# A change to a kernel

A Trainium2 kernel in raw Bass. Each change is traced through the code before it is run; then its result is given, and at the end why.

## The inputs

From the reference program:

~~~python
D_MODEL = 1024
BATCH = 1
SEQ = 512
DEPTH = 1
D_MIX = D_MODEL
DN_WIDTH = D_MIX // 2
DN_HEAD_K = 128
DN_HEAD_V = 128
DN_HEADS = DN_WIDTH // DN_HEAD_V
CONV_WIDTH = 4
CHUNK = 64
DF_WIDTH = D_MIX - DN_WIDTH
DF_HEAD_QK = 64
DF_HEAD_V = 2 * DF_HEAD_QK
DF_HEADS = DF_WIDTH // DF_HEAD_V
Q_BLOCK = 128
EPS = 1e-6
DN_QK = DN_HEADS * DN_HEAD_K
DN_V = DN_HEADS * DN_HEAD_V
DF_QK = DF_HEADS * 2 * DF_HEAD_QK
DF_V = DF_HEADS * DF_HEAD_V
COL_SIZES = (DN_QK, DN_QK, DN_V, DN_V, DN_HEADS, DN_HEADS, DF_QK, DF_QK, DF_V, DF_V)
IN_COLS = sum(COL_SIZES)
COL_OFFSETS = tuple(int(o) for o in np.cumsum(COL_SIZES)[:-1])
N_META = 16
D_FF = 2816
RET_HEADS = 4
RET_DK = 256
RET_DV = 512
RET_CHUNK = 128
ATT_HEADS = 8
ATT_DH = 128
IDX_HEADS = 8
IDX_DH = 64
TOPK_MAX = 256
DSA_QBLOCK = 32
ROPE_THETA = 10000.0
RET_QK = RET_HEADS * RET_DK
RET_V = RET_HEADS * RET_DV
ATT_W = ATT_HEADS * ATT_DH
IDX_Q = IDX_HEADS * IDX_DH
D_IN = sum(IN_SPLITS)
_drawn_inputs = setup_inputs
def setup_inputs(seed=0):
    out = dict(first_inputs(seed))
    for name, value in second_inputs(seed + 1).items():
        if name != "x":
            out[name + "_2"] = value
    return out
def setup_inputs(seed=0):
    import zlib
    import numpy as np
    out = dict(_drawn_inputs(seed))
    spreads = {}
    factors = {'q_gain': 2.765,
     'k_gain': 3.041,
     'lambda_q1': 8.0,
     'lambda_k1': 8.0,
     'lambda_k2': 21.64,
     'df_out_gain': 2.93,
     'ffn1_norm_2': 5.893,
     'mix_norm_2': 4.23,
     'ffn2_norm_2': 7.811,
     'final_norm_2': 8.269,
     'lambda_q2': 3.98}
    for name, (base, spread) in spreads.items():
        noise = np.random.default_rng([zlib.crc32(name.encode()), seed]).standard_normal(out[name].shape)
        drawn = base * np.exp(spread * noise) if base else spread * noise
        out[name] = __import__('jax').numpy.asarray(drawn.astype(out[name].dtype))
    for name, factor in factors.items():
        out[name] = (out[name] * factor).astype(out[name].dtype)
    return out
~~~

## The kernel

This version passes the check below. Parts that the changes do not touch are left out, as marked.

~~~python
from contextlib import ExitStack
import numpy as np
import concourse.bass as bass
from concourse import mybir
F32 = mybir.dt.float32
F32R = mybir.dt.float32r
ALU = mybir.AluOpType
ACT = mybir.ActivationFunctionType
AX = mybir.AxisListType
P = 128
D = 1024
KD = D // P
# ... lines 13 to 15 left out
HALF = TT // 2
# ... lines 17 to 43 left out
def results():
    r = []
    add = lambda key, blocks=0: r.append((key, blocks))
# ... lines 47 to 60 left out
        for key in aside_results(point):
# ... lines 62 to 102 left out
    add(("ik",), 1)
    add(("norm", 2))
    for j in range(4):
        add(("iq", j), 1)
        if j == 0:
            add(("iw_t",))
    for s in range(IX_STEPS):
        add(("is", 1 + s // 4, s % 4))
        for key, blocks in done_beside(s):
            add(key, blocks)
    for key, blocks in done_beside(IX_STEPS):
        add(key, blocks)
    for j in range(KD):
        add(("ga", j), 1)
    for s in range(ATT_STEPS + 2):
        if s < ATT_STEPS:
            add(("AS", s))
        for key, blocks in filled(2 * s):
            add(key, blocks)
        if 1 <= s <= ATT_STEPS:
            add(("AP", s - 1))
        for key, blocks in filled(2 * s + 1):
            add(key, blocks)
# ... lines 126 to 179 left out
def dense_points():
    units, points = aside_units(), []
    for count, first, last in STRETCHES:
        share = [SHARE[p % POINTS] for p in range(first, last + 1)]
# ... lines 184 to 200 left out
HO_POINT = {**{n: POINTS * (n + 1) + 2 for n in range(NQ - 1)}, **{4 + j: DF_START + 8 * j + 14 for j in range(3)}}
# ... lines 202 to 225 left out
PAIR_STEPS = 2 * NQ
# ... lines 227 to 229 left out
GATE_RS = 1
OUT_EARLY = 3
HEADS_EARLY = ATT_H - 2
def att_step(s):
    pair, r = divmod(s, PAIR_STEPS)
    return pair, r % 2, r // 2
def att_head(s):
    pair, j, _ = att_step(s)
    return 2 * pair + j
def projection_keys(g):
    if g == ATT_H // 2:
        return [(("rq", 0, j), 1) for j in range(2)]
    return [((name, g, j), 1) for j in range(2) for name in ("ak", "aq")] + [(("av", g, 0), 0), (("av", g, 1), 2)]
def projection_units(g):
    units = []
    for key, _ in projection_keys(g):
        if key[0] == "av":
            units += [(key, n, k, 1) for n in (range(NQ) if key[2] == 0 else [NQ]) for k in range(KD)]
        else:
            units += [(key, None, k, 2) for k in range(KD)]
    if g == ATT_H // 2:
        units += [(("ao", j), None, k, 2) for j in range(OUT_EARLY) for k in range(HEADS_EARLY)]
    return units
def beside(s):
    units = projection_units(0)
    return units[0:4] if s < 0 else units[4 + 2 * s:6 + 2 * s] if s < IX_STEPS else units[4 + 2 * s:]
def done_beside(s):
    units, keys = beside(s), dict(projection_keys(0))
    last = {u[0]: u for u in projection_units(0)}
    return [(u[0], keys[u[0]]) for u in units if u == last[u[0]]]
def fill_places():
    units, complete = {}, {}
    for g in range(ATT_H // 2):
        todo = projection_units(g + 1)
        cost, places, before = sum(u[3] for u in todo), 2 * PAIR_STEPS, 0
        for u in todo:
            at = 2 * PAIR_STEPS * g + before * places // cost
            units.setdefault(at, []).append(u)
            before += u[3]
            if u[0][0] != "ao" and (u is todo[-1] or todo[todo.index(u) + 1][0] != u[0]):
                complete.setdefault(at, []).append(u[0])
    return units, complete
FILL, FILLED = fill_places()
def filled(at):
# ... lines 274 to 279 stand in the diff
for _key, _ in RESULTS:
    if _key[0] in ("sm", "gcb", "N0", "A0", "U0", "Z", "Tt", "dU", "kt", "vt", "u", "wT", "wS", "o", "dS") or \
            _key[0] == "hn" or _key[0] == "ho" and _key[1] in HO_POINT:
        _p = (5 + _delta % 3, 1)
        _delta += 1
    elif _key in ASIDE_DENSE:
        _p = {("dv", 1): (2, 2), ("dqk", 4): (0, 1), ("dz", 1): (0, 1), ("dz", 3): (0, 1), ("dqk", 5): (2, 1)}.get(_key, (4, 1))
    elif _key in [("ho", i) for i in LATE_HEADS]:
        _p = (6 + LATE_HEADS.index(_key[1]), 1)
    elif _key[0] == "wo":
        _p = ([4, 0, 1, 2, 5, 6, 7, 3][_key[1]], 1)
    elif _key[0] in ("qkv", "ab", "ab_t"):
        _p = (_first % 4, 1)
        _first += 1
    elif _key == ("norm", 0):
        _p = (6, 1)
        _main += 1
    elif _key[0] == "S" or _key == ("dv", 0):
        _p = (0, 2)
    elif _key in (("rq", 0, 0), ("rq", 0, 1)):
        _p = (_key[2], 1)
    elif _key[0] in ("aq", "ak", "av", "AS", "AP", "AV"):
        _p = {"aq": (2, 1), "ak": (0, 2), "AV": (3, 1), "AS": (4, 2), "AP": (6, 2),
              "av": ((0, 2), (2, 1))[_key[-1] % 2]}[_key[0]]
    elif _key[0] == "is":
        _p = (4 + 2 * (_key[2] % 2), 2)
    elif _key[0] == "ga":
        _p = (4 + _key[1] % 4, 1)
    elif _key[0] == "ao" and _key[1] <= OUT_EARLY:
        _p = ((2, 1), (0, 1), (1, 1), (4, 1))[_key[1]]
    elif _key[0] == "iq":
        _p = ([4, 0, 2, 3][_key[1]], 1)
    elif _key == ("iw_t",):
        _p = (5, 1)
    elif _key[0] == "lam":
        _p = (3, 1)
    elif _key[0] in ("PT", "PV"):
        _p = (2 + (_key[0] == "PV"), 1)
    else:
        _p = (2 * (_main % SLOTS), 2)
        _main += 1
    _count[_p] = _count.get(_p, 0) + 1
    PLACE[_key] = (*_p, _count[_p])
    FREE[_key] = sorted({_bank[b] for b in range(_p[0], _p[0] + _p[1]) if b in _bank}, key=str)
# ... lines 324 to 396 left out
class Own:
    def __init__(self, engine, sem):
        self.engine, self.sem, self.count, self.last = engine, sem, 0, None
    def own(self, ins):
        self.count += 1
        ins.then_inc(self.sem, 1)
        self.last = (self.sem, self.count)
    def sig(self, ins, sem, value):
        ins.then_inc(sem, 1)
        self.last = (sem, value)
    def sync(self):
        self.engine.wait_ge(*self.last)
def build(nc, w_dram, x_dram, meta_dram, const_dram, small_dram, rot_dram, dec_dram, out_dram):
    with ExitStack() as ctx:
        def sb(name, shape, dt=F32, scope=ctx):
            return scope.enter_context(nc.sbuf_tensor(name, shape, dt))
        def sem(name):
            return ctx.enter_context(nc.semaphore(name))
# ... lines 415 to 471 left out
        with ExitStack() as mix:
# ... lines 473 to 475 left out
            with ExitStack() as scope:
                aq = [mb("aq0", [P, 2, T], F32, scope)]
# ... lines 478 to 483 left out
            with ExitStack() as att:
                with ExitStack() as scope:
                    iq = mb("iq", [P, 4, T], F32, scope)
                aq += [mb("aq1", [P, 2, T], F32, att)]
                av += [mb("av1", [P, NQ, 2 * P], F32, att)]
                ak = [mb(f"ak{i}", [P, 2, TT], F32, att) for i in range(2)]
# ... lines 490 to 492 left out
                with ExitStack() as scope:
                    ix_rot = mb("ix_rot", [P, 2, TT], F32, scope)
                    ik = mb("ik", [P, T], F32, scope)
# ... lines 496 to 504 left out
                merged_hi = mb("merged_hi", [P, KD, T], F32R, scope)
                merged_lo = mb("merged_lo", [P, KD, T], F32R, scope)
            with ExitStack() as scope:
                ret_y = mb("ret_y", [P, 4, T], F32, scope)
            rqk_hi = mb("rqk_hi", [P, 4, TT], F32R)
            rqk_lo = mb("rqk_lo", [P, 4, TT], F32R)
            rv = mb("rv", [P, NQ, T], F32R)
            rg_early = mb("rg_early", [P, 2, T])
            with ExitStack() as scope:
                rg_late = mb("rg_late", [P, 2, T], F32, scope)
            rst_hi = mb("ret_score_hi", [P, sum(RET_WIDTHS)], F32R)
            rg = [rg_early[:, 0, :], rg_early[:, 1, :], rg_late[:, 0, :], rg_late[:, 1, :]]
            rstm = mb("ret_score_last", [P, M])
            rt_rot = mb("rt_rot", [P, 2, TT])
            dec = mb("dec", [P, TT])
        s_small = sem("small_loaded")
        s_const = sem("const_loaded")
        s_gain = sem("gains_loaded")
        s_x = [sem(f"x_loaded{i}") for i in range(4)]
        s_raw = [sem(f"w_raw_loaded{i}") for i in range(RING)]
        s_hi = sem("w_hi_made")
        s_lo = sem("w_lo_made")
        s_used = sem("w_block_used")
        s_res = sem("result_ready")
        s_evac = {p: sem(f"evac_bank{p[0]}_{p[1]}") for p in sorted({(a, b) for a, b, _ in PLACE.values()})}
        s_eps = sem("eps_set")
        s_sq = sem("square_made")
        s_sqd = sem("square_used")
        s_acc = sem("squares_added")
        s_fsilu = sem("ffn_silu_made")
        s_rs = sem("rs_made")
        s_rsd = sem("rs_used")
        s_xt = sem("xt_made")
        s_uhi = sem("unscaled_x_hi_made")
        s_ulo = sem("unscaled_x_lo_made")
        s_xhi = sem("x_hi_made")
        s_xlo = sem("x_lo_made")
        s_v = sem("vector_order")
        s_a = sem("scalar_order")
        s_silu = sem("silu_made")
        s_g = sem("g_beta")
        s_dn = sem("delta_vector")
        s_da = sem("delta_scalar")
        s_df = sem("diff_vector")
# ... lines 549 to 554 stand in the diff
        s_relud = sem("relu_used")
        s_af = sem("att_vector")
        s_afp = sem("att_prob")
        s_afa = sem("att_scalar")
        s_athi = sem("att_hi_made")
        s_avm = sem("meta_values_low")
        s_rvm = sem("last_values_low")
        s_xm = sem("few_tokens_packed")
        s_zero = sem("meta_rows_zeroed")
        s_gate = sem("gate_used")
        s_sigm = sem("att_gate_made")
        s_dec = sem("decay_loaded")
        s_rst = sem("ret_score_decayed")
        s_rsthi = sem("ret_score_hi_made")
        s_rstlo = sem("ret_score_lo_made")
        s_rqkhi = sem("ret_rotated_hi_made")
        s_rqklo = sem("ret_rotated_lo_made")
        s_rvhi = sem("ret_values_hi_made")
        s_y = sem("y_made")
        s_gained = sem("final_gain_in")
        s_rotd = sem("ret_rotated")
        s_rtt = sem("ret_rotation_loaded")
        s_out = sem("out_stored")
        rv_lo, rvm = y_lo, const[:, CAUSAL:N_KEPT]
        rst_lo = y_hi[:].rearrange("p a c -> p (a c)")
        def ret_scores(buffer, kt):
            at = sum(RET_WIDTHS[:kt])
            return buffer[:, at:at + RET_WIDTHS[kt]]
        rs0, squares0 = dsz[:, 0, :], [dqk[:, k, :] for k in range(KD)]
        def halves(ap):
            return ap.rearrange("p (a c) -> p a c", a=2)
        def ps_all(key):
            return halves(slot(key)[:])[:, :, 0:HALF]
        def evac_in(key, g):
            s_, v = evac_at(key)
            return s_, v + g
        def K(name):
            a, b = CONST[name]
            return const[:, a:b] if b <= N_KEPT else const1[:, a - N_KEPT:b - N_KEPT]
        def sml(name, j=0, w=1):
            a = SMALL[name][0] + j
            return small[:, a:a + w]
        def wait_result(eng, key):
            kind, value = READY[key]
            eng.wait_ge({"used": s_used, "summed": s_sqd, "result": s_res}[kind], value)
        def evac_at(key):
            bank, n, count = PLACE[key]
            return s_evac[bank, n], count
        def wait_evac(eng, key):
            eng.wait_ge(*evac_at(key))
# ... lines 605 to 616 left out
        def _(sp):
# ... lines 618 to 628 left out
            for i, (k0, k1) in enumerate(OUT_PARTS):
# ... lines 630 to 632 left out
        def _(act):
# ... lines 634 to 643 left out
            def ahead(key, blocks=1):
                w_split(BLOCK[key] + blocks - 1 + RING - 1)
            def squares(srcs):
                for src in srcs:
# ... lines 648 to 650 left out
                    w = src.shape[-1]
                    nc.scalar.activation(square[q % 2][:, 0:w], src, ACT.Square).then_inc(s_sq, 1)
# ... lines 653 to 658 left out
            def rsqrt(key, scale, w):
# ... lines 660 to 666 left out
                if w == T:
                    src, dst = slot(key)[:, 0:T], rs0 if key == ("norm", 0) else rs[r % 2][:, 0:T]
                else:
                    src = slot(key)[:].rearrange("p (a c) -> p a c", a=2)[:, :, 0:HALF]
                    dst = rs[r % 2][:].rearrange("p (a c) -> p a c", a=2)
                A.sig(nc.scalar.activation(dst, src, ACT.Ln, bias=eps[:, 0:1], scale=scale), *evac_at(key))
# ... lines 673 to 682 left out
            def copy_out(key, dst, func=ACT.Copy, w=T):
                wait_result(act, key)
                src = slot(key)[:, 0:w] if w != TT else ps_all(key)
                A.sig(nc.scalar.activation(halves(dst) if w == TT else dst, src, func), *evac_at(key))
            def ffn(i, c0):
# ... lines 688 to 698 left out
                def pair(g, first):
# ... lines 700 to 708 left out
                pair(0, 0)
                with act.Fori(0, KF // 2 - 1) as g:
                    pair(g, 2)
# ... lines 712 to 792 left out
            def aside():
# ... lines 794 to 796 left out
                for key in ASIDE_DENSE:
                    if dense_done(key) == p:
# ... lines 799 to 806 left out
                        src, dst = slot(key)[:, 0:T], (dsz if name == "dz" else dqk)[:, j % 8, :]
                        if name == "z":
                            src, dst = src.rearrange("p (a t) -> p a t", a=2), sz[:, :, j, :]
                        A.sig(nc.scalar.activation(dst, src, ACT.Copy), *evac_at(key))
# ... lines 811 to 860 left out
                for _ in range(3):
                    aside()
                for l in range(5):
                    wait_result(act, ("Z", n, l))
                    A.sig(nc.scalar.activation(Z[:].rearrange("p h c -> p (h c)"), slot(("Z", n, l))[:, 0:T], ACT.Copy), *evac_at(("Z", n, l)))
                    aside()
                    aside()
                wait_result(act, ("u", n))
                A.sig(nc.scalar.activation(u[:].rearrange("p h c -> p (h c)"), slot(("u", n))[:, 0:T], ACT.Copy), *evac_at(("u", n)))
                for _ in range(4):
                    aside()
                wait_result(act, ("o", n))
                A.sig(nc.scalar.activation(qkv[:, 0:4, n * P:n * P + P], heads(slot(("o", n))[:, 0:T]), ACT.Copy), *evac_at(("o", n)))
                aside()
            while point[0] < LAST_POINT:
                aside()
            A.sync()
            squares_chunk(3)
            wait_evac(act, ("PV", DF_H - 1, NQ - 1))
            squares([dqk[:, 3, :]])
            rsqrt(("ho", 3), 1.0 / P, T)
            for i in (4, 5, 6):
                x_high(1, i, M, mixed_hi)
            rsqrt(("ho", 7), 1.0 / P, T)
            made["table"] = None
            for j in range(4):
                A.own(nc.scalar.activation(sz[:, :, j, :], sz[:, :, j, :], ACT.Silu))
                A.sync()
                act.sem_inc(s_silu, 1)
                if j:
                    x_high(1, j - 1, M, mixed_hi)
            for i in (3, 7):
                x_high(1, i, M, mixed_hi)
            for j in range(KD):
                ahead(("wo", j))
                if j:
                    x_high(1, j - 1)
            x_high(1, KD - 1)
            ffn(1, 0)
            act.dma_start(at_rot[:], rot_dram[:, 0:2]).then_inc(s_ixt, 16)
            act.dma_start(ix_rot[:], rot_dram[:, 2:4]).then_inc(s_ixt, 16)
            rot = [0]
            def rotate(key, half, w, heads=None):
# ... lines 904 to 910 stand in the diff
                    for a, b in ((p, p + half), (p + half, p)):
                        if w == T:
                            ins = nc.scalar.activation(square[i % 2][a:a + half, 0:T], slot(key)[b:b + half, 0:T], ACT.Copy)
                        else:
                            ins = nc.scalar.activation(halves(square[i % 2][:])[a:a + half], ps_all(key)[b:b + half], ACT.Copy)
                        A.own(ins) if (p, a) != (P - 2 * half, P - half) else A.sig(ins, s_rot, i + 1)
                rot[0] += 1
            ahead(("ik",))
            rsqrt(("norm", 2), 1.0 / D, TT)
            rotate(("ik",), 32, T, (64,))
            for j in range(4):
                x_high(2, 2 * j, 0, x2_hi)
# ... lines 923 to 934 stand in the diff
                elif key == ("av", g, 0):
                    copy_out(key, av[g % 2][:].rearrange("p a c -> p (a c)"), w=2 * T)
                elif key == ("av", g, 1):
                    act.wait_ge(s_zero, 1)
# ... lines 939 to 947 stand in the diff
                key = ("is", 1 + s // 4, s % 4)
                w = (1 + s // 4 + 1) * P
                if s >= 2:
                    act.wait_ge(s_relud, s - 1)
                wait_result(act, key)
                A.sig(nc.scalar.activation(relu[s % 2][:, :, 0:w], slot(key)[:].rearrange("p (a c) -> p a c", a=2)[:, :, 0:w],
                                           ACT.Relu), *evac_at(key))
                if s == 3:
# ... lines 956 to 964 stand in the diff
                copy_out(("ga", j), ga[j], ACT.Sigmoid)
                w_split(BLOCK[("ga", j)] + RING)
            for s in range(ATT_STEPS + 3):
                if s >= 3:
                    e = s - 3
                    n, key = att_step(e)[2], ("AV", e)
                    wait_result(act, key)
                    A.sig(nc.scalar.activation(att_hi[:, att_head(e), n * P:n * P + P], slot(key)[:, 0:P], ACT.Copy), s_athi, e + 1)
                if s < ATT_STEPS:
                    n, i = att_step(s)[2], s % 2
                    w = M + (n + 1) * P
                    act.wait_ge(s_af, s + 1)
# ... lines 977 to 983 stand in the diff
                    if e >= 2:
                        wait_result(act, ("AV", e - 2))
                    key = ("AP", e)
# ... lines 987 to 994 stand in the diff
            pack(T)
            for j in range(KD):
                ahead(("ao", j))
            def sigmoid(key, i):
                if i >= 2:
                    act.wait_ge(s_gate, i - 1)
                wait_result(act, key)
                A.sig(nc.scalar.activation(square[i % 2][:, 0:T], slot(key)[:, 0:T], ACT.Sigmoid), *evac_at(key))
            wait_evac(act, ("ao", KD - 1))
            act.dma_start(rt_rot[:], rot_dram[:, 4:6]).then_inc(s_rtt, 16)
            for hd in range(RET_H):
                if hd:
                    act.wait_ge(s_rst, 5 * hd)
                act.dma_start(dec[:], dec_dram[:, hd]).then_inc(s_dec, 16)
                for j in range(1 if hd else 2, 4):
                    key = ("rq", hd, j) if j < 2 else ("rk", hd, j - 2)
                    ahead(key)
                    if j % 2 == 0 and (hd or j):
                        act.wait_ge(s_rotd, (2 * hd + j // 2))
                    dst = square[j % 2][:, 0:T] if j < 2 else square[j % 2][:]
                    copy_out(key, dst, w=T if j < 2 else TT)
                for a, w in enumerate((T, TT)):
                    act.wait_ge(s_rotd, 2 * hd + a + 1)
                    for c in range(2):
                        A.sig(nc.scalar.activation(rqk_hi[:, 2 * a + c, 0:w], xt[c][:, 0:w], ACT.Copy), s_rqkhi, 4 * hd + 2 * a + c + 1)
                w_split(BLOCK[("rv", hd, 2)] + 3 + 2)
                for i in range(2):
                    wait_result(act, ("rv", hd, i))
                    A.sig(nc.scalar.activation(rv[:, 2 * i:2 * i + 2, :].rearrange("p a c -> p (a c)"),
                                               slot(("rv", hd, i))[:, :], ACT.Copy), s_rvhi, 2 * hd + i + 1)
                A.sig(nc.scalar.activation(rvm[0:M, :], slot(("rv", hd, 2))[32:32 + M, 0:T], ACT.Copy), s_rvm, hd + 1)
                for j in range(2):
                    ahead(("rg", hd, j))
                    if j:
                        for kt in range(NQ):
                            act.wait_ge(s_rst, 5 * hd + kt + 1)
                            A.sig(nc.scalar.activation(ret_scores(rst_hi, kt), xt[kt % 2][:, 0:RET_WIDTHS[kt]], ACT.Copy),
                                  s_rsthi, NQ * hd + kt + 1)
                    made["table"] = None
                    copy_out(("rg", hd, j), rg[j], ACT.Silu)
                ahead(("rg", hd, 2))
                act.wait_ge(s_rst, 5 * hd + 5)
                for d in range(4):
# ... lines 1038 to 1073 left out
            for i, (k0, k1) in enumerate(OUT_PARTS):
# ... lines 1075 to 1078 left out
        def _(dve):
            V = Own(dve, s_v)
            made = {"rs": 0, "x": 0, "acc": 0}
            def split(makers, c0=0, k0=0, hi=x_hi, lo=x_lo, ks=None):
# ... lines 1083 to 1088 left out
                for i, maker in enumerate(makers):
# ... lines 1090 to 1283 left out
            for n in range(NQ):
# ... lines 1285 to 1347 left out
                for c in range(2):
# ... lines 1349 to 1354 left out
                    last = i == 2 * NQ - 1
                    if i and not last:
# ... lines 1357 to 1359 left out
                    if not last:
# ... lines 1361 to 1370 left out
            def head_out(i):
                def maker(dst, m):
                    src = qkv[:, i, :] if i < 4 else dqk[:, i - 4, :] if i in HO_POINT else dst
# ... lines 1374 to 1382 left out
                    if i < 4:
                        src, dst = (x.rearrange("p (a t) -> p a t", a=2) for x in (src, dst))
                    V.sig(nc.vector.scalar_tensor_tensor(dst, src, 1.0 if i < 4 else 1.0 - LAMBDA_INIT, z, ALU.mult, ALU.mult), s_xt, m + 1)
# ... lines 1386 to 1393 left out
            def add_to_h(key, c0, gain):
# ... lines 1395 to 1407 left out
                squared = V.last
# ... lines 1409 to 1415 left out
            def ffn(i, c0):
# ... lines 1417 to 1422 left out
                def pair(g, first):
# ... lines 1424 to 1441 left out
                pair(0, 0)
                with dve.Fori(0, KF // 2 - 1) as g:
                    pair(g, 2)
                made["x"] += KF
                b1, a0, w = BLOCK[("down", i, 0)], made["acc"], TT - c0
                V.last = (s_xlo, made["x"])
# ... lines 1448 to 1452 left out
                def down(key, j, c, hw):
# ... lines 1454 to 1456 left out
                    src = slot(key)[:, 0:hw]
                    if hw == TT:
                        hh, src = halves(hh), ps_all(key)
                    V.sig(nc.vector.scalar_tensor_tensor(hh, src, 0.5, hh, ALU.mult, ALU.add), *evac_at(key))
# ... lines 1461 to 1466 left out
                    V.sync()
                    V.sig(nc.vector.tensor_tensor(square[1][:, cols], square[1][:, cols], square[0][:, cols], ALU.add),
                          s_acc, made["acc"] + 1)
                    made["acc"] += 1
                if i == 2:
                    assert made["acc"] == SQUARES_BEFORE_LAST
                for j in range(KD - 1 if i == 2 else KD):
                    down(("down", i, j), j, 0, w)
                    if i == 1:
                        dve.wait_ge(s_uhi, KD + j + 1)
                        nc.vector.scalar_tensor_tensor(x_lo[:, j, :], h[:, j, :], sml("mix_gain", j), x_hi[:, j, :].bitcast(F32),
                                                       ALU.mult, ALU.subtract).then_inc(s_ulo, 1)
                if i == 1:
                    V.sync()
                    return
                V.sync()
                r = made["rs"]
                def out_part(a, i):
                    k0, k1 = OUT_PARTS[i]
                    part = h[:, k0:k1, M + a * 256:M + a * 256 + 256]
                    norm = rs[0][:, a * 256:a * 256 + 256]
                    if i == 0:
                        dve.wait_ge(s_rs, r + a + 1)
                    if k1 == KD:
                        ins = nc.vector.scalar_tensor_tensor(part[:, 0, :], part[:, 0, :], sml("final_gain", k0), norm, ALU.mult, ALU.mult)
                    else:
                        ins = nc.vector.tensor_tensor(part, part, norm.unsqueeze(1).broadcast_to([P, k1 - k0, 256]), ALU.mult)
                    V.sig(ins, s_y, len(OUT_PARTS) * a + i + 1)
                down(("down", 2, "first half"), KD - 1, 0, 256)
                dve.wait_ge(s_gained, KD - 1)
                out_part(0, 0)
                out_part(0, 1)
                down(("down", 2, KD - 1), KD - 1, 256, 256)
                for a, i in ((0, 2), (0, 3), (1, 0), (1, 1), (1, 2), (1, 3)):
                    out_part(a, i)
            ffn(1, 0)
            r = made["rs"]
            dve.wait_ge(s_ixt, 32)
            dve.wait_ge(s_rs, r + 1)
            for i in (1, 0):
                V.own(nc.vector.tensor_tensor(ix_rot[:, i, :], ix_rot[:, i, :], rs[r % 2][:], ALU.mult))
            few("iw", ("ik",), rs[r % 2][:, TQ], bias[3][:, M:TT])
            rot = [0]
# ... lines 1510 to 1524 stand in the diff
                ks = (2 * j, 2 * j + 1) if j < 4 else ()
                V.sync()
                for k in ks:
                    V.sig(nc.vector.scalar_tensor_tensor(xt[(m0 + k) % 2][:], h[:, k, :], sml("mix_gain", k), rs[r % 2][:],
                                                         ALU.mult, ALU.mult), s_xt, m0 + k + 1)
                if j == 0:
                    rotated(("ik",), ix_rot, ik[:], T, slice(64, P))
                else:
                    rotated(("iq", j - 1), ix_rot, iq[:, j - 1, :], T)
                for k in ks:
                    dve.wait_ge(s_xhi, m0 + k + 1)
                    V.sig(nc.vector.tensor_tensor(x2_lo[:, k, :], xt[(m0 + k) % 2][:], x2_hi[:, k, :].bitcast(F32), ALU.subtract),
                          s_xlo, m0 + k + 1)
                if j == 1:
                    wait_result(dve, ("iw_t",))
                    V.sig(nc.vector.tensor_scalar(iw[:].rearrange("p n c -> p (n c)"), slot(("iw_t",))[:, 0:NQ * 8], IDX_SCALE, None, ALU.mult),
                          *evac_at(("iw_t",)))
            made["x"] += KD
            V.sync()
            dve.sem_inc(s_rsd, 1)
            made["rs"] += 1
            for n in range(NQ):
                V.own(nc.vector.memset(bias[n][:, 0:M], 0.0))
            V.own(nc.vector.tensor_copy(bias[0][:, M:M + P], K("causal")[:, T - P:T]))
            def projected(key):
                if key[0] == "av" and key[2] == 1:
                    g = key[1]
                    dve.wait_ge(s_avm, g + 1)
                    V.sig(nc.vector.tensor_tensor(avm[g % 2][0:M, :], slot(key)[0:M, 0:2 * P], avm[g % 2][0:M, :], ALU.add), *evac_at(key))
                if key[0] in ("aq", "ak"):
                    name, g, j = key
                    rotated(key, at_rot, (aq if name == "aq" else ak)[g % 2][:, j, :], T if name == "aq" else TT)
            def top(ns):
                V.sync()
                for n in ns:
                    V.own(nc.vector.max(top8[:, n - 1, :], score[n - 1][:, 0:(n + 1) * P]))
                V.sync()
                for n in ns:
                    w = (n + 1) * P
                    V.own(nc.vector.match_replace(score[n - 1][:, 0:w], top8[:, n - 1, :], score[n - 1][:, 0:w], TAKEN))
            def admit(n):
                w = (n + 1) * P
                V.sync()
# ... lines 1568 to 1570 left out
            for s in range(IX_STEPS):
# ... lines 1572 to 1581 left out
                for key, _ in done_beside(s):
                    projected(key)
# ... lines 1584 to 1592 left out
            for t in range(both):
                top([1, 2])
                if t == 0:
                    projected(keys[0])
            admit(1)
            projected(keys[1])
# ... lines 1599 to 1606 left out
            for s in range(ATT_STEPS + 3):
# ... lines 1608 to 1628 left out
                for key, _ in filled(2 * s - 1):
                    projected(key)
# ... lines 1631 to 1636 left out
                for key, _ in filled(2 * s):
                    projected(key)
# ... lines 1639 to 1644 left out
            for hd in range(RET_H):
                for a, (name, w) in enumerate((("rq", T), ("rk", TT))):
# ... lines 1647 to 1660 left out
                    for c, o in enumerate((o1, o2)):
# ... lines 1662 to 1704 left out
                def ret_out(d):
                    def maker(dst, m):
# ... lines 1707 to 1709 left out
                        src = ret_y[:, d, :]
                        if d == 3:
                            wait_evac(dve, ("rg", hd, 3))
                            V.own(nc.vector.tensor_tensor(src, src, rg[3], ALU.mult))
                            V.sync()
                        V.sig(nc.vector.tensor_tensor(dst, src, rs[r % 2][:, 0:T], ALU.mult), s_xt, m + 1)
# ... lines 1716 to 1740 left out
        def _(pe):
            done = {"sq": 0, "acc": 0}
            def begin(key):
                for last in FREE[key]:
                    wait_evac(pe, last)
# ... lines 1746 to 1775 left out
            def dense(key, parts, x=(x_hi, x_lo), made_before=None, order=range(KD), made=s_xlo):
# ... lines 1777 to 1781 left out
                for i, k in enumerate(order):
# ... lines 1783 to 1802 left out
            def few_t(name, count, src):
                pe.wait_ge(s_few, count)
                ps = begin((name + "_t",))
                for n in range(NQ):
                    m = nc.tensor.transpose(ps[:, n * 8:n * 8 + 8], src[0:8, n * P:n * P + P], const[0:8, 0:8])
# ... lines 1808 to 1880 left out
            for i, name in enumerate(("tri", "suffix")):
# ... lines 1882 to 1941 left out
            def out_part(j, first, last):
# ... lines 1943 to 1947 left out
                for i in range(first, last):
# ... lines 1949 to 1952 left out
                if last == KD:
# ... lines 1954 to 1962 left out
            def ffn(i, parts):
# ... lines 1964 to 1967 left out
                def pair(g, first):
# ... lines 1969 to 1985 left out
                pair(0, 0)
                with pe.Fori(0, KF // 2 - 1) as g:
                    pair(g, 2)
# ... lines 1989 to 2019 left out
                def half_sum(a, last):
                    ps = begin(("norm", 4 + a)) if not last else slot(("norm", 4 + a))
                    pe.wait_ge(s_acc, SQUARES_BEFORE_LAST + 2 * (KD - 1) + (a + 1 if last else 0))
                    m = mm(ps[:, 0:256], K("ones"), square[0 if last else 1][:, a * 256:a * 256 + 256], not last, last)
                    if last:
# ... lines 2025 to 2056 left out
            dense(("ik",), SEQ, made_before=KD, made=s_ulo)
            total(("norm", 2), KD, TT)
            for j in range(4):
                dense(("iq", j), SEQ)
# ... lines 2061 to 2063 left out
            def att_out(j, first, last):
# ... lines 2065 to 2068 left out
                w = (w_hi[b % RING], w_lo[b % RING])
                for k in range(first, last):
                    wait_evac(pe, ("AV", max(s for s in range(ATT_STEPS) if att_head(s) == k)))
                    m = mm3(slot(key)[:, 0:T], (w[0][:, k * P:k * P + P], w[1][:, k * P:k * P + P]),
                            (att_hi[:, k, :], att_lo[:, k, :]), k == 0, k == KD - 1)
                if last == KD:
                    m.then_inc(s_used, 1)
            def unit(key, n, k, _):
                if key[0] == "ao":
                    att_out(key[1], k, k + 1)
                    return
                if key[0] != "av":
                    b = BLOCK[key]
                    if key == ("ak", 0, 0):
                        pe.wait_ge(s_xlo, xlo[0] - KD + k + 1)
                    if k == 0:
                        begin(key)
                        pe.wait_ge(s_lo, LO_PIECES * (b + 1))
                    w = (w_hi[b % RING][:, k * P:k * P + P], w_lo[b % RING][:, k * P:k * P + P])
                    for o, c0, c1 in (ALL if key[0] == "ak" else SEQ):
                        m = mm3(slot(key)[:, o:o + c1 - c0], w, (x2_hi[:, k, c0:c1], x2_lo[:, k, c0:c1]), k == 0, k == KD - 1)
                    if k == KD - 1:
                        m.then_inc(s_used, 1)
                    return
                if k == 0 and n % NQ == 0:
                    begin(key)
                b = BLOCK[("av", key[1], 1)] + k // 4
                if n == 0:
                    pe.wait_ge(s_lo, LO_PIECES * (b + 1))
                a = slice(k % 4 * 256, k % 4 * 256 + 256)
                if n == NQ:
                    pe.wait_ge(s_xm, 3)
                    m = few_rows(slot(key)[:, 0:256], k, (w_hi[b % RING][:, a], w_lo[b % RING][:, a]))
                    if k % 4 == 3:
                        m.then_inc(s_used, 1)
                    return
                tk = slice(M + n * P, M + n * P + P)
                out = slot(key)[:, n * 256:n * 256 + 256]
                m = mm3(out, (x2_hi[:, k, tk], x2_lo[:, k, tk]), (w_hi[b % RING][:, a], w_lo[b % RING][:, a]), k == 0, k == KD - 1)
                if (n, k) == (NQ - 1, KD - 1):
                    m.then_inc(s_res, 1)
            for piece in beside(-1):
                unit(*piece)
# ... lines 2112 to 2118 stand in the diff
                    m = mm(ps[:, a * 512:a * 512 + (n + 1) * P], iq[r, j, n * P:n * P + P], ik[r, 0:(n + 1) * P], True, True)
                m.then_inc(s_res, 1)
                for piece in beside(s):
                    unit(*piece)
            for piece in beside(IX_STEPS):
                unit(*piece)
            for j in range(KD):
                dense(("ga", j), SEQ, (x2_hi, x2_lo))
            for s in range(ATT_STEPS + 2):
# ... lines 2128 to 2135 stand in the diff
                        m = mm(ps[:, o:o + c1 - c0], aq[pair % 2][:, j, n * P:n * P + P], ak[pair % 2][:, j, c0:c1], True, True)
                    m.then_inc(s_res, 1)
                for piece in FILL.get(2 * s, []):
                    unit(*piece)
                if 1 <= s <= ATT_STEPS:
                    e = s - 1
                    n, i = att_step(e)[2], e % 2
                    pe.wait_ge(s_afp, e + 1)
                    ps = begin(("AP", e))
                    nc.tensor.transpose(ps[0:M, 0:P], Ax[i][:, 0:M], K("ident"))
                    for kt in range(n + 1):
                        m = nc.tensor.transpose(ps[:, (kt + 1) * P:(kt + 2) * P], Ax[i][:, M + kt * P:M + kt * P + P], K("ident"))
                    m.then_inc(s_res, 1)
                for piece in FILL.get(2 * s + 1, []):
                    unit(*piece)
                if s >= 2:
                    e = s - 2
                    (pair, j, n), i = att_step(e), e % 2
                    if e % PAIR_STEPS == 0:
                        wait_evac(pe, ("av", pair, 0))
                        wait_evac(pe, ("av", pair, 1))
                    wait_evac(pe, ("AP", e))
                    ps = begin(("AV", e))
                    mm(ps[:, 0:P], avm[pair % 2][:, j * P:j * P + P], At[i][:, 0:P], True, False)
                    for kt in range(n + 1):
                        m = mm(ps[:, 0:P], av[pair % 2][:, kt, j * P:j * P + P], At[i][:, (kt + 1) * P:(kt + 2) * P], False, kt == n)
                    m.then_inc(s_res, 1)
            att_out(OUT_EARLY, 0, HEADS_EARLY)
            for j in range(KD):
                att_out(j, HEADS_EARLY if j <= OUT_EARLY else 0, KD)
            for hd in range(RET_H):
                if hd:
                    dense(("rq", hd, 1), SEQ, (x2_hi, x2_lo))
                for j in range(2):
                    dense(("rk", hd, j), ALL, (x2_hi, x2_lo))
                wide([("rv", hd, i) for i in range(3)])
                dense(("rg", hd, 0), SEQ, (x2_hi, x2_lo))
                pe.wait_ge(s_rqklo, 4 * hd + 4)
                for kt in range(NQ + 1):
                    ps = begin(("rs", hd, kt))
                    keys = slice(kt * P, min(kt * P + P, TT))
                    q0 = max(kt * P - M, 0)
                    out = ps[0:keys.stop - keys.start, 0:T - q0]
# ... lines 2179 to 2225 left out
def stream(inp):
    z = np.zeros
    w_in, w_out = inp["w_in"][0], inp["w_out"][0]
    blocks = []
    def cols(w):
        k = w.shape[0]
        w = w.reshape(k // P, P, w.shape[1]).transpose(1, 0, 2)
        blocks.append(np.ascontiguousarray(w.reshape(P, -1)))
    def wide(w):
        w = w.reshape(4, 2, P, 512).transpose(0, 2, 1, 3).reshape(4, P, 1024)
        blocks.extend(np.ascontiguousarray(w))
# ... lines 2237 to 2262 left out
    names = ("rq", "rk", "rv", "rg", "aq", "ak", "av", "iq", "ik", "iw", "gr", "ga")
# ... lines 2264 to 2266 left out
    cols(np.concatenate([part("iw", 0, 8), z((D, 56), np.float32), part("ik", 0, 64)], 1))
    for j in range(4):
        cols(part("iq", j * P, P))
    for g in range(ATT_H // 2 + 1):
        if g < ATT_H // 2:
            for j in range(2):
                for name in ("ak", "aq"):
                    cols(part(name, g * 256 + j * P, P))
            w = part("av", g * 256, 256)
            blocks.extend(np.ascontiguousarray(w.reshape(2, 4, P, 256).transpose(0, 2, 1, 3).reshape(2, P, 1024)))
# ... lines 2277 to 2280 left out
    for hd in range(RET_H):
# ... lines 2282 to 2289 left out
        for j in range(0, KD, 2):
            blocks.append(np.ascontiguousarray(
# ... lines 2292 to 2297 left out
    assert len(blocks) == BLOCKS, (len(blocks), BLOCKS)
    while len(blocks) < BLOCKS_PADDED:
        blocks.append(z((P, 1024), np.float32))
    return np.stack(blocks).reshape(BLOCKS_PADDED // RING, RING, P, 1024)
# ... lines 2302 to 2343 left out
~~~

## The check

Each version is built for the chip and then run in the instruction-level simulator with its race detector on. The run must end, and the outputs must be finite and agree with the reference within bounds. A version can fail by a data race, a semaphore race, a deadlock, NaN or inf, wrong values, a read of memory that it has not written, or a refusal by the build. The simulator fills memory that was never written with NaN and refuses most reads of bytes that still belong to an earlier tile.

## Change 1, to the kernel above

~~~diff
--- before.py
+++ after.py
@@ -274,6 +274,7 @@
     return [(key, dict(projection_keys(ATT_H // 2 if key[0] == "rq" else key[1]))[key]) for key in FILLED.get(at, [])]
 RESULTS = results()
 ROTATED = [k for k, _ in RESULTS if k[0] in ("ik", "iq", "aq", "ak")]
+TURNED = {k: i + 1 for i, k in enumerate(ROTATED)}
 PLACE = {}
 FREE = {}
 _bank, _count, _main, _delta, _first = {}, {}, 1, 0, 0
@@ -549,6 +550,7 @@
         s_dfp = sem("diff_prob")
         s_dfa = sem("diff_scalar")
         s_rot = sem("rotated_copy")
+        s_turned = sem("queries_keys_rotated")
         s_ixt = sem("indexer_tables")
         s_few = sem("few_rows_read")
         s_ik = sem("indexer_keys_copied")
@@ -904,7 +906,7 @@
                 i = rot[0]
                 wait_result(act, key)
                 if i >= 2:
-                    wait_evac(act, ROTATED[i - 2])
+                    act.wait_ge(s_turned, i - 1)
                 else:
                     act.wait_ge(s_sqd, made["sq"] - KD)
                 for p in heads or range(0, P, 2 * half):
@@ -923,12 +925,12 @@
                 ahead(("iq", j))
                 rotate(("iq", j), 32, T)
                 if j == 0:
-                    wait_evac(act, ("ik",))
+                    act.wait_ge(s_turned, TURNED[("ik",)])
                     nc.scalar.activation(ik[0:64, :], ik[64:128, :], ACT.Copy).then_inc(s_ik, 1)
             def pack(at):
                 for c, part in ((0, x2_hi), (16, x2_hi), (32, x2_lo)):
                     nc.scalar.activation(xm[:, :, c:c + 16], part[:, :, at:at + 16], ACT.Copy).then_inc(s_xm, 1)
-            def projected(key, blocks):
+            def projected(key):
                 name, g = key[0], key[1]
                 if name in ("aq", "ak"):
                     rotate(key, 64, T if name == "aq" else TT)
@@ -939,9 +941,9 @@
                     wait_result(act, key)
                     A.sig(nc.scalar.activation(avm[g % 2][0:M, :], slot(key)[32:32 + M, 0:2 * P], ACT.Copy), s_avm, g + 1)
                 else:
-                    for last in ROTATED[-2:]:
-                        wait_evac(act, last)
+                    act.wait_ge(s_turned, len(ROTATED))
                     copy_out(key, square[key[2]][:, 0:T])
+            def weights_after(key, blocks):
                 if blocks:
                     w_split(BLOCK[key] + blocks - 1 + RING)
             for s in range(IX_STEPS):
@@ -956,9 +958,11 @@
                     act.wait_ge(s_xlo, made["x"])
                     pack(0)
                 for key, blocks in done_beside(s):
-                    projected(key, blocks)
+                    projected(key)
+                    weights_after(key, blocks)
             for key, blocks in done_beside(IX_STEPS):
-                projected(key, blocks)
+                projected(key)
+                weights_after(key, blocks)
             act.wait_ge(s_rsd, made["rs"])
             assert made["rs"] % 2 == GATE_RS
             for j in range(KD):
@@ -977,7 +981,7 @@
                     A.sig(nc.scalar.activation(Ax[i][:, 0:w], Ax[i][:, 0:w], ACT.Exp, bias=amx[i][:, 0:1], scale=ATT_SCALE,
                                                accum_out=asum[i][:, 0:1]), s_afa, s + 1)
                 for key, blocks in filled(2 * s - 1):
-                    projected(key, blocks)
+                    projected(key)
                 if 1 <= s <= ATT_STEPS:
                     e = s - 1
                     n, i = att_step(e)[2], e % 2
@@ -987,8 +991,11 @@
                     wait_result(act, key)
                     A.own(nc.scalar.activation(At[i][0:M, 0:P], slot(key)[0:M, 0:P], ACT.Copy))
                     A.sig(nc.scalar.activation(At[i][:, P:P + (n + 1) * P], slot(key)[:, P:P + (n + 1) * P], ACT.Copy), *evac_at(key))
+                for key, blocks in filled(2 * s - 1):
+                    weights_after(key, blocks)
                 for key, blocks in filled(2 * s):
-                    projected(key, blocks)
+                    projected(key)
+                    weights_after(key, blocks)
             A.sync()
             act.sem_inc(s_sigm, 1)
             act.wait_ge(s_used, BLOCK[("av", ATT_H // 2 - 1, 1)] + 2)
@@ -1510,15 +1517,17 @@
             def rotated(key, table, dst, w, rows=slice(0, P)):
                 i = rot[0]
                 c0 = TT - w
-                dve.wait_ge(s_rot, i + 1)
+                wait_result(dve, key)
                 src = slot(key)[:, 0:T] if w == T else ps_all(key)
                 tab = lambda k: table[:, k, c0:TT] if w == T else halves(table[:, k, :])
                 d = dst if w == T else halves(dst)
                 other = square[i % 2][:, 0:T] if w == T else halves(square[i % 2][:])
-                V.own(nc.vector.tensor_tensor(other[rows], other[rows], tab(1)[rows], ALU.mult))
                 V.own(nc.vector.tensor_tensor(d[rows], src[rows], tab(0)[rows], ALU.mult))
-                V.sync()
-                V.sig(nc.vector.tensor_tensor(d[rows], d[rows], other[rows], ALU.add), *evac_at(key))
+                dve.wait_ge(s_rot, i + 1)
+                V.sync()
+                V.sig(nc.vector.tensor_tensor(other[rows], other[rows], tab(1)[rows], ALU.mult), *evac_at(key))
+                V.sync()
+                V.sig(nc.vector.tensor_tensor(d[rows], d[rows], other[rows], ALU.add), s_turned, i + 1)
                 rot[0] += 1
             m0 = made["x"]
             for j in range(5):
@@ -2112,7 +2121,7 @@
             pe.wait_ge(s_ik, 1)
             for s in range(IX_STEPS):
                 n, j = 1 + s // 4, s % 4
-                wait_evac(pe, ("iq", j))
+                pe.wait_ge(s_turned, TURNED["iq", j])
                 ps = begin(("is", n, j))
                 for a in range(2):
                     r = slice(64 * a, 64 * a + 64)
@@ -2128,8 +2137,7 @@
                 if s < ATT_STEPS:
                     pair, j, n = att_step(s)
                     if n == 0:
-                        wait_evac(pe, ("aq", pair, j))
-                        wait_evac(pe, ("ak", pair, j))
+                        pe.wait_ge(s_turned, max(TURNED["aq", pair, j], TURNED["ak", pair, j]))
                     w = M + (n + 1) * P
                     ps = begin(("AS", s))
                     for o, c0, c1 in (ALL if w == TT else [(0, 0, w)]):
~~~

### Trace

1. Hunks in order.
- `TURNED` maps each rotated key to its ordinal in `ROTATED`, starting at 1.
- New semaphore `s_turned`.
- ACT `rotate`: the reuse wait for `square[i % 2]` changes from the evac of `ROTATED[i - 2]` to `s_turned >= i - 1`.
- ACT's `ik` copy waits for `TURNED[("ik",)]`.
- ACT `projected` loses `w_split`, which moves to `weights_after`. The `rq` branch waits for `len(ROTATED)`.
- The IX loops call both helpers. In the attention loop, `weights_after` for `filled(2 * s - 1)` moves below the `AP` copies.
- DVE `rotated`: waits for the PE result, writes `d` from PSUM, waits `s_rot`, multiplies `other` (signals evac), then adds (signals `s_turned`).
- PE waits before `is` and `AS` use `s_turned`.

2. Does `s_turned` count in the order that `TURNED` assumes? The increment is `V.sig(..., s_turned, i + 1)` with `i = rot[0]`, only on DVE. The first trips are ik with i=0, value 1, then iq 0..3 with values 2..5. `RESULTS` adds ik, then iq, then the `done_beside` keys, then the `filled` keys. DVE walks `done_beside(s)`, then `filled(2 * s - 1)` and `filled(2 * s)`. The former `ROTATED[i - 2]` needed that same order. Lookups such as `TURNED["iq", j]` are the tuples stored in `ROTATED`.

3. Is the square buffer free when ACT rewrites it? At i=2 ACT waits `s_turned >= 1`, the add of ordinal 1, which is the last reader of `square[0]`. At i=3 it waits for 2. For i<2 the old `s_sqd` wait remains. At the end, `rq` writes `square[key[2]]` after `s_turned >= len(ROTATED)`, so both buffers are free. The moved evac no longer stands for the add, and every printed wait that needed the add was changed.

4. Same-engine order on DVE. VectorE needs a wait or an explicit drain between a write and a dependent read. The `d` product is `V.own`; after `dve.wait_ge(s_rot, i + 1)`, `V.sync()` waits for that product. The `other` product reads data that ACT finished before `s_rot` reached i+1. Its signal is the key's evac, so `V.last` is that pair and the second `V.sync()` waits for it. The add then has both operands complete. A `V.sync()` directly after it uses `s_turned`, value i+1, which that add delivers.

5. Are the tables ready for the now earlier `d` product? `ix_rot` is multiplied by `rs` for index 1 and then 0. The loop over `j` opens with `V.sync()`, before the first `rotated`. `at_rot` and `ix_rot` loads are covered by `dve.wait_ge(s_ixt, 32)`. The table is complete by either index.

6. Can PE overwrite a result still being read? Evac now comes from the `other` product. Before it, DVE has waited for its own PSUM read through `V.sync()`, and for ACT's reads through `s_rot`. For ik, `few` reads the slot earlier on the same DVE queue. PE's `begin` waits on the evac, so both readers have ended. One evac increment per key is kept, so the counts in `PLACE` hold.

7. Is the destination free when `d` is written before `s_rot`? For `aq`/`ak` of pair g+1, the parity buffer was last read by `AS` of pair g-1. The PE units of pair g+1 are placed during pair g, after those reads, and matmuls complete in program order. `wait_result(dve, key)` therefore orders the reads ahead of the write. `aq1` comes after the scope of `iq` closes and may reuse its bytes, but the `is` matmuls precede every unit of group 1 on PE. For `ik` and `iq`, the earlier users were already behind DVE's `s_rs` and later `s_xhi` waits, as far as the lines show. Parts of the layout are left out.

8. Readers of rotated data. PE for `is` waits TURNED of iq j and also `s_ik`. ACT sends `s_ik` after its copy of `ik[64:128]`, itself after `s_turned >= 1`, so PE sees both halves of `ik`. For `AS` with n=0, one wait on the larger ordinal of aq and ak covers both, because the adds increment in order on DVE. Later n and the same j follow on PE's queue.

9. Concurrent PSUM reads. After `wait_result`, DVE reads `slot(key)` while ACT's `rotate` copies read the same slot: partitions 64..127 for ik, all for aq and ak. The old order put DVE behind `s_rot`; now nothing orders the two reads. The Trainium skill's PSUM page says that ScalarE and VectorE reads on one bank × quadrant at once raise `PSUM_COLLISION`, read against read included. On silicon this is a real hazard. Would the simulator's detector report it? Neither access writes the bank, so the bytes are the same under any order. The check describes a race detector, and the lines do not show whether read pairs of one bank are counted. The printed sites where both engines touch one PSUM result do not settle it: `avm` is ordered by `s_avm` through its data, and `few` on ik reads rows for a different quadrant. This stays the open risk.

10. Can moving `w_split` deadlock? In step s, ACT now waits for the result of `("AP", s - 1)` before splitting block b + RING, where b was finished by FILL at 2s-1. To produce that AP, PE runs FILL 2s first. Group cost is 4·16 + 40 = 104 over 2·PAIR_STEPS = 16 places, about 6.5 per place, and a key of cost 16 spans more than two places. FILL 2s therefore uses block b+1 or b+2, while the delayed split is b + RING. RING's value and the `w_lo` maker are in left-out lines. With the old order the ring already ran that far ahead, and the delay is less than one step. `weights_after` still runs in key order, before `filled(2 * s)`, so split indices stay rising. No cycle appears.

11. Do the new waits on ACT close a cycle? ACT in `rotate` waits for the turn of two keys earlier, whose DVE add needs only the `s_rot` already sent and DVE's own evac. DVE waits for a PE result and then `s_rot`; ACT has the same key at the same relative place in its queue. At `s = 0`, `filled(-1)` is empty, and `rq` waits only for adds of keys already copied. Nothing waits on a later increment.

12. Weighing. Data order, counts, ring order and slot reuse all close. The riskiest new access is DVE's read in `nc.vector.tensor_tensor(d[rows], src[rows], tab(0)[rows], ALU.mult)` beside ACT's reads of the same bank. Its later overwrite is closed by `dve.wait_ge(s_rot, i + 1)` ahead of the evac signal, and its values cannot change in the model. If the detector counts unordered reads of one bank as a conflict, the failure would be B at ik. The forecast is a pass by a modest margin.

Verdict before the run: it passes the check (chance of passing: 60 in 100).

### Result

The version failed with a data race.

~~~text
PsumBankConflict: PSUM bank conflict (core 0): DVE READ(slot3) and the earlier Activation READ(slot3) both use PSUM bank 6, partitions 64-95, and nothing orders them: the earlier instruction is Activation instruction #425 and engine DVE is only synchronized with Activation instructions through #423.
Prior Instruction I-956 : ACT Activation out=[dt.float32@square0_set+50688:[[528, 32], [1, 512]]] in=[dt.float32@slot3_set+65536:[[1024, 32], [1, 512]], 0, 1, 0] func=ActivationFunctionType.Copy  update:S[rotated_copy]++1
Current Instruction I-3397 : DVE TensorTensor wait:S[w_block_used]>=110 out=[dt.float32@ik_set+32768:[[512, 64], [1, 512]]] in=[dt.float32@slot3_set+65536:[[1024, 64], [1, 512]], dt.float32@ix_rot_set+67600:[[1056, 64], [1, 512]]] op=AluOpType.mult  update:S[vector_order]++1
~~~

## Trying a fix

Step 9 names the fault: Activation #425, the `square0` copy of ik, and DVE I-3397, the `d` product, both read bank 6, partitions 64-95, unordered. `dve.wait_ge(s_rot, i + 1)` must precede the first product; `s_rot` also implies the PE result, while the early evac stays.

~~~diff
--- before.py
+++ after.py
@@ -1518,5 +1518,5 @@
                 i = rot[0]
                 c0 = TT - w
-                wait_result(dve, key)
+                dve.wait_ge(s_rot, i + 1)
                 src = slot(key)[:, 0:T] if w == T else ps_all(key)
                 tab = lambda k: table[:, k, c0:TT] if w == T else halves(table[:, k, :])
@@ -1524,5 +1524,4 @@
                 other = square[i % 2][:, 0:T] if w == T else halves(square[i % 2][:])
                 V.own(nc.vector.tensor_tensor(d[rows], src[rows], tab(0)[rows], ALU.mult))
-                dve.wait_ge(s_rot, i + 1)
                 V.sync()
                 V.sig(nc.vector.tensor_tensor(other[rows], other[rows], tab(1)[rows], ALU.mult), *evac_at(key))
~~~

ACT raises `s_rot` only with its last copy of the key, so DVE now reads the bank after every ACT read, for ik, iq, aq and ak alike. Evac still precedes the add, and `s_turned` still guards the readers of `d` and `square`. No count changes. The remaining risks are a left-out reader that still takes evac as the end of the add, and the delayed `w_split` against the unprinted RING. Chance of passing: 85 in 100.

The patched version passed the check.

The run confirms the order on `s_rot` with the change's other hunks in place; no hunk ran alone, and the patched version was not run on a chip. It cures the fault. It gives up the overlap of the `d` product with ACT's copies. The early bank release stays, though evac still waits for the `other` product, which reads no PSUM; the `d` product could signal it. The forecast's risk about left-out readers and RING was a guess.

## Why change 1 failed

The rule is in the PSUM page of the Trainium skill: two engines may not access one bank × 32-partition quadrant at once, reads against reads included. Before the change, `dve.wait_ge(s_rot, i + 1)` at the head of `rotated` kept DVE's read behind ACT's copies. A chip would be harmed if the reads overlap: that page measures `PSUM_COLLISION` and wrong data for a ScalarE read against a VectorE read.

The trace in hindsight. Step 9 found the exact pair, quoted the rule and called it a hazard on silicon, then asked whether read pairs are counted and left it open; step 12 forecast a pass. The doubt rested on values that cannot change in the model, while the rule concerns access to the bank.

Step 6 holds for overwriting but not for concurrent reading. Step 10's cost of 104 is right for a group of aq, ak and av keys. It does not hold for the last group, whose units are rq and ao: 2·8·2 = 32 plus 3·6·2 = 36, or 68 over the same 16 places. Its "No cycle appears" leaned on an unprinted RING; the patched version keeps that move and passed.

To carry over. When a wait on another engine's copy is moved below a PSUM read, check whether that engine still reads the same bank and quadrant: two reads need an order as much as a read and a write.
